# A change to a kernel

A Trainium2 kernel in raw Bass. Each change is traced through the code before it is run; then its result is given, and at the end why.

## The inputs

From the reference program:

~~~python
D_MODEL = 1024
BATCH = 1
SEQ = 1024
DEPTH = 1
MIX_WIDTH = D_MODEL
HEAD_DIM = 64
ATT_WIDTH = MIX_WIDTH // 2
ATT_HEADS = ATT_WIDTH // HEAD_DIM
IDX_HEADS = 4
IDX_DIM = HEAD_DIM
TOPK_MAX = 256
Q_BLOCK = 128
ROPE_THETA = 10000.0
INDEXER_SCALE = (IDX_HEADS ** -0.5) * (IDX_DIM ** -0.5)
SSD_WIDTH = MIX_WIDTH - ATT_WIDTH
SSD_HEAD_DIM = 64
SSD_HEADS = SSD_WIDTH // SSD_HEAD_DIM
SSD_GROUPS = 2
D_STATE = 64
CONV_WIDTH = 4
CONV_CH = SSD_WIDTH + 2 * SSD_GROUPS * D_STATE
CHUNK = 128
N_GROUPS_MOE = 4
EXPERTS_PER_GROUP = 4
N_EXPERTS = N_GROUPS_MOE * EXPERTS_PER_GROUP
TOP_K_IN_GROUP = 2
EXPERT_FF = 256
ALPHA = (2 * DEPTH) ** 0.25
BETA = (8 * DEPTH) ** -0.25
LN_EPS = 1e-5
IN_SPLIT_SIZES = (ATT_WIDTH, HEAD_DIM, HEAD_DIM, IDX_HEADS * IDX_DIM, IDX_DIM, IDX_HEADS, SSD_WIDTH, CONV_CH, SSD_HEADS)
IN_WIDTH = sum(IN_SPLIT_SIZES)
IN_SPLIT_POINTS = tuple(int(v) for v in np.cumsum(IN_SPLIT_SIZES)[:-1])
DEPTH_2 = 2
GRID_W = 64
NA_WIN_H = 8
NA_WIN_W = 16
def setup_inputs(seed=0):
    out = dict(first_inputs(seed))
    for name, value in second_inputs(seed + 1).items():
        if name != "x":
            out[name + "_2"] = value
    return out
def setup_inputs(seed=0):
    import zlib
    import numpy as np
    out = dict(_drawn_inputs(seed))
    spreads = {}
    factors = {'b_route_group': 5.802, 'b_route_expert': 5.144, 'swa_sink_2': 8.0, 'mla_q_norm_2': 2.681}
    for name, (base, spread) in spreads.items():
        noise = np.random.default_rng([zlib.crc32(name.encode()), seed]).standard_normal(out[name].shape)
        drawn = base * np.exp(spread * noise) if base else spread * noise
        out[name] = jnp.asarray(drawn.astype(out[name].dtype))
    for name, factor in factors.items():
        out[name] = (out[name] * factor).astype(out[name].dtype)
    return out
~~~

## The kernel

This version passes the check below. Parts that the changes do not touch are left out, as marked.

~~~python
from contextlib import ExitStack
import numpy as np
import concourse.bass as bass
from concourse import mybir
F32 = mybir.dt.float32
F32R = mybir.dt.float32r
U32 = mybir.dt.uint32
ALU = mybir.AluOpType
ACT = mybir.ActivationFunctionType
AX = mybir.AxisListType
P = 128
S = 1024
D = 1024
T = S // P
KD = D // P
HALF = 512
# ... lines 17 to 21 left out
TOPK = 256
# ... lines 23 to 25 left out
EXPERTS = 16
# ... lines 27 to 46 left out
CAP = 128
HIDE = -1e30
TAKEN = -3e38
BLOCKS = (2 * S - EXPERTS) // P + EXPERTS
class Book:
    def __init__(self, nc):
        self.nc = nc
        self.before = None
        self.count = 0
class Stage:
# ... lines 57 to 60 left out
    def __enter__(self):
        book = self.book
        nc = book.nc
        book.count += 1
        self.own = ExitStack()
        self.sems = [self.own.enter_context(nc.semaphore(f"{n}_{book.count}")) for n in self.names]
        self.opened = ExitStack()
        block = self.opened.enter_context(nc.Block(no_gpsimd_drain=False))
        old = book.before.sems if book.before else []
# ... lines 70 to 77 left out
    def __exit__(self, kind, value, trace):
# ... lines 79 to 85 left out
        if self.book.before:
            self.book.before.own.close()
        self.book.before = self
        return False
class Chain:
    def __init__(self, eng, sem):
        self.eng, self.sem, self.n = eng, sem, 0
    def step(self, ins):
        ins.then_inc(self.sem, 1)
        self.n += 1
        self.eng.wait_ge(self.sem, self.n)
def tile(t, size=P):
    return slice(t * size, (t + 1) * size)
def spread(ap, shape):
    return ap.unsqueeze(len(shape) - 1).broadcast_to(shape)
def turn(book, ps, ident, rows, turned, width, gain=None, meanwhile=()):
    nc = book.nc
    chunks = width // P
    groups = [(c, h) for c in range(chunks) for h in range(2)]
    with Stage(book, "turned_full", "read_by_act", "read_by_dve", meanwhile=meanwhile) as (block, full, by_act, by_dve):
        @block.tensor
        def _(pe):
            for g, (c, h) in enumerate(groups):
# ... lines 109 to 118 left out
        def _(act):
            for g, (c, h) in enumerate(groups):
# ... lines 121 to 128 left out
        def _(dve):
            for g, (c, h) in enumerate(groups):
# ... lines 131 to 138 left out
def root_mean_squares(book, rows, segments, eps, stats, junk, source=None, meanwhile=()):
# ... lines 140 to 143 left out
    with Stage(book, "rows_in0", "rows_in1", "rows_in2", "rows_in3", "squares", "means", "roots", "dve_steps",
# ... lines 145 to 152 left out
        def _(act):
            for t in range(T):
                if source is not None:
                    act.wait_ge(rows_in[t // 2], 16)
                for j, (a, b) in enumerate(segments):
                    if t * n + j >= 2:
                        act.wait_ge(squares, t * n + j - 1)
                    nc.scalar.activation(junk[:, (t * n + j) % 2, 0:b - a], rows[:, t, a:b], ACT.Square,
                                         accum_out=ss[:, t, j:j + 1]).then_inc(squares, 1)
# ... lines 162 to 165 left out
        def _(dve):
            chain = Chain(dve, steps)
            dve.wait_ge(squares, T * n)
            for j, (a, b) in enumerate(segments):
                ins = nc.vector.tensor_scalar(ss[:, :, j], ss[:, :, j], 1.0 / (b - a), eps, ALU.mult, ALU.add)
                if j == n - 1:
                    ins.then_inc(means, 1)
                else:
                    chain.step(ins)
            dve.wait_ge(roots, 1)
            chain.step(nc.vector.reciprocal(root, root))
            for t in range(T):
                for j, (a, b) in enumerate(segments):
                    nc.vector.tensor_scalar(rows[:, t, a:b], rows[:, t, a:b], root[:, t, j:j + 1], None, ALU.mult)
def layer_norm(book, rows, gain, shift, stats, after):
    nc = book.nc
    by_pool, by_dve = range(3), range(3, T)
    with ExitStack() as ctx, Stage(book, "moments", "roots", "dve_steps", "centred", "pool_gained",
# ... lines 184 to 186 left out
        bn = ctx.enter_context(nc.sbuf_tensor(f"bn{book.count}", [P, T, 2, 6], F32))
        mv = ctx.enter_context(nc.sbuf_tensor(f"mv{book.count}", [P, T, 2], F32))
# ... lines 189 to 191 left out
        def _(dve):
            chain = Chain(dve, steps)
            for t in range(T):
                for h in range(2):
                    ins = nc.vector.bn_stats(bn[:, t, h, :], rows[:, t, tile(h, HALF)])
            chain.step(ins)
            for t in range(T):
                ins = nc.vector.bn_aggr(mv[:, t, :], bn[:, t, :, :])
            chain.step(ins)
# ... lines 201 to 210 left out
            for n, t in enumerate(by_dve):
# ... lines 212 to 236 left out
def turn_split(book, ps, ident, rows, high, low, width, gain=None):
    nc = book.nc
    groups = [(c, h) for c in range(width // P) for h in range(2)]
    with Stage(book, "turned_full", "high_ready", "low_ready") as (block, full, high_ready, low_ready):
        @block.tensor
        def _(pe):
            for g, (c, h) in enumerate(groups):
# ... lines 244 to 249 left out
        def _(act):
            for g, (c, h) in enumerate(groups):
# ... lines 252 to 258 left out
        def _(dve):
            for g, (c, h) in enumerate(groups):
# ... lines 261 to 268 left out
def split_products(nc, out, pairs):
    terms = [t for lh, ll, rh, rl in pairs for t in ((lh, rh), (lh, rl), (ll, rh))]
    for n, (left, right) in enumerate(terms):
        last = nc.tensor.matmul(out, left, right, start=(n == 0), stop=(n == len(terms) - 1))
    return last
def rotate(book, ps, turner, cos, sin, raw, chunks, parts=P):
    nc = book.nc
    order, chunks = chunks, len(chunks)
    with ExitStack() as ctx, Stage(book, "turned_full", "cos_done", "sin_done", "rotated") as (
            block, full, cos_done, sin_done, rotated):
        by_cos = ctx.enter_context(nc.sbuf_tensor(f"by_cos{book.count}", [P, 2, S], F32))
        by_sin = ctx.enter_context(nc.sbuf_tensor(f"by_sin{book.count}", [P, 2, S], F32))
        @block.tensor
        def _(pe):
            for n in range(chunks):
                if n >= 4:
                    pe.wait_ge(sin_done, n - 3)
                for h in range(2):
                    last = nc.tensor.matmul(ps[0:parts, 2 * (n % 4) + h, :], turner[0:parts, 0:parts],
                                            raw[0:parts, order[n], tile(h, HALF)], start=True, stop=True)
                last.then_inc(full, 1)
        @block.gpsimd
        def _(pool):
            for n in range(chunks):
                if n >= 2:
                    pool.wait_ge(rotated, n - 1)
                nc.gpsimd.tensor_tensor(by_cos[0:parts, n % 2, :], raw[0:parts, order[n], :], cos[0:parts, :],
                                        ALU.mult).then_inc(cos_done, 1)
        @block.vector
        def _(dve):
            for n in range(chunks):
# ... lines 300 to 307 left out
                nc.vector.tensor_tensor(raw[0:parts, order[n], :], by_cos[0:parts, n % 2, :], by_sin[0:parts, n % 2, :],
                                        ALU.add).then_inc(rotated, 1)
def attend(book, ps, ident, items, scale, widest):
    nc = book.nc
    N = len(items)
    groups = [(n, j) for n, item in enumerate(items) for j in range((item["keys"] // P + 3) // 4)]
    count = [len([1 for m, _ in groups if m == n]) for n in range(N)]
    first = [sum(count[:n]) for n in range(N)]
    by_act = [items[n]["add"] is not None or g % 2 == 0 for g, (n, _) in enumerate(groups)]
    def copied(eng, act_copied, dve_copied, g):
        if by_act[g]:
            eng.wait_ge(act_copied, sum(by_act[:g + 1]))
        else:
            eng.wait_ge(dve_copied, g + 1 - sum(by_act[:g + 1]))
    with ExitStack() as ctx, Stage(
# ... lines 323 to 326 left out
        sb = lambda name, shape: ctx.enter_context(nc.sbuf_tensor(f"{name}{book.count}", shape, F32))
# ... lines 328 to 335 left out
        def raw(n, a=0, b=P):
            flat = ps[:, 2 * (n % 2):2 * (n % 2) + 2, :].rearrange("p a b -> p (a b)")
            return flat[a:b, 0:items[n]["keys"]]
        @block.tensor
        def _(pe):
            def score(n):
# ... lines 342 to 344 left out
                for a, b, q, k in item["scores"]:
                    for h in range((item["keys"] + BANK - 1) // BANK):
                        lo, hi = h * BANK, min((h + 1) * BANK, item["keys"])
# ... lines 348 to 350 left out
            score(0)
            score(1)
            for n, item in enumerate(items):
                pe.wait_ge(probs_ready, n + 1)
                chunks = item["keys"] // P
                for j in range(count[n]):
# ... lines 357 to 363 left out
                if n + 2 < N:
                    score(n + 2)
                if n >= 2:
                    pe.wait_ge(written, n - 1)
                for j in range(count[n]):
# ... lines 369 to 377 left out
        def _(act):
            def exponentials(n):
# ... lines 380 to 386 left out
                source = logits[:, n % 2, 0:item["keys"]] if item["add"] else raw(n)
                nc.scalar.activation(probs[:, n % 2, 0:item["keys"]], source, ACT.Exp, scale=scale,
                                     bias=less[:, s4], accum_out=total[:, s4]).then_inc(probs_ready, 1)
# ... lines 390 to 393 left out
            for n, item in enumerate(items):
                for j in range(count[n]):
                    g = first[n] + j
                    if by_act[g]:
# ... lines 398 to 400 left out
                        w = min(4, item["keys"] // P - 4 * j) * P
# ... lines 402 to 406 left out
        def _(dve):
            chain = Chain(dve, steps)
            def maxima(n):
# ... lines 410 to 416 left out
                if item["add"]:
                    for a, b, add in item["add"]:
                        ins = nc.vector.tensor_tensor_reduce(
                            logits[a:b, n % 2, 0:item["keys"]], raw(n, a, b), add, 1.0, -3e38, ALU.add, ALU.max,
                            m[a:b, :])
                        if b < P:
                            ins.then_inc(steps, 1)
                            chain.n += 1
                    chain.step(ins)
# ... lines 426 to 431 left out
            def write(n):
# ... lines 433 to 439 left out
                dve.wait_ge(values_used, first[n] + count[n])
# ... lines 441 to 444 left out
            for n, item in enumerate(items):
                for j in range(count[n]):
                    g = first[n] + j
                    if not by_act[g]:
# ... lines 449 to 451 left out
                        w = min(4, item["keys"] // P - 4 * j) * P
# ... lines 453 to 456 left out
def project_index(book, ps, A, xt, raw, small):
    nc = book.nc
    with ExitStack() as ctx, Stage(book, "x_in0", "x_in1", "w_in", "w_rows_in", "full", "read") as (
            block, x_in0, x_in1, w_in, w_rows_in, full, read):
        x_in = [x_in0, x_in1]
        wt = ctx.enter_context(nc.sbuf_tensor("wt_index", [P, len(INDEX_CHUNKS), KD, P], F32))
        wr = ctx.enter_context(nc.sbuf_tensor("wr_small", [P, KD, SMALL], F32))
# ... lines 464 to 480 left out
                    last.then_inc(full, 1)
                    g += 1
            pe.wait_ge(w_rows_in, 16)
            for t in range(T):
                if g >= 8:
                    pe.wait_ge(read, g - 7)
                for k in range(KD):
                    last = nc.tensor.matmul(ps[:, g % 8, 0:SMALL], xt[:, k, tile(t)], wr[:, k, :],
                                            start=(k == 0), stop=(k == KD - 1))
                last.then_inc(full, 1)
                g += 1
        @block.scalar
        def _(act):
            g = 0
            for h in range(2):
                for chunk in INDEX_CHUNKS:
                    act.wait_ge(full, g + 1)
                    nc.scalar.activation(raw[:, chunk, tile(h, HALF)], ps[:, g, :], ACT.Copy).then_inc(read, 1)
                    g += 1
            for t in range(T):
                act.wait_ge(full, g + 1)
                nc.scalar.activation(small[:, t, :], ps[:, g % 8, 0:SMALL], ACT.Copy).then_inc(read, 1)
# ... lines 503 to 525 stand in the diff
        w_in = [w_in0, w_in1, w_in2]
        sb = lambda name, shape: ctx.enter_context(nc.sbuf_tensor(name, shape, F32))
        wt = sb("wt", [P, M, KD, P])
        wz = wt[:, 0:4, :, :].rearrange("p m k c -> p (m k c)").rearrange("p (k w) -> p k w", w=ROWS_Z)
# ... lines 530 to 537 stand in the diff
            for n, (a, b) in enumerate(pieces):
                sp.dma_start(wt[:, a:b], A["w_turned"][:, a:b]).then_inc(w_in[n], 16)
            sp.wait_ge(projected, 8)
            sp.dma_start(wz, A["w_rows_z"]).then_inc(w_z_in, 16)
        @block.gpsimd
        def _(pool):
            nc.gpsimd.memset(xbc[:, :, 0:CONV - 1], 0.0).then_inc(edge_zero, 1)
        @block.tensor
        def _(pe):
            n = 0
            for what, i in order:
                if what == "project":
                    m, part = groups[i]
                    if i >= 4:
                        pe.wait_ge(kept, i - 3)
                    if m is None:
                        pe.wait_ge(w_z_in, 16)
                    else:
                        pe.wait_ge(w_in[piece_of[m]], 16)
                    for k in range(KD):
                        if m is None:
                            lhs, rhs = xt[:, k, tile(part)], wz[:, k, :]
# ... lines 560 to 563 left out
                    continue
                keys = (i + 1) * P
                for h in range(IDX_HEADS):
# ... lines 567 to 569 left out
                    for b in range((keys + BANK - 1) // BANK):
                        lo, hi = b * BANK, min((b + 1) * BANK, keys)
# ... lines 572 to 574 left out
                    n += 1
        @block.scalar
        def _(act):
            n = 0
            for what, i in order:
                if what == "project":
                    m, part = groups[i]
                    act.wait_ge(projected, i + 1)
                    out = z[:, part, :] if m is None else chunks[m][:, tile(part, HALF)]
                    nc.scalar.activation(out, ps[:, 4 + i % 4, :], ACT.Copy).then_inc(kept, 1)
                    continue
                keys = (i + 1) * P
                for h in range(IDX_HEADS):
                    act.wait_ge(full, n + 1)
                    if n >= 4:
                        act.wait_ge(scored, n - 3)
                    flat = ps[:, 2 * (n % 2):2 * (n % 2) + 2, :].rearrange("p a b -> p (a b)")
                    nc.scalar.activation(relu[:, n % 4, 0:keys], flat[:, 0:keys], ACT.Relu).then_inc(positive, 1)
                    n += 1
        @block.vector
        def _(dve):
            chain = Chain(dve, steps)
# ... lines 597 to 612 stand in the diff
                        ins = nc.vector.tensor_scalar(sc, relu[:, n % 4, 0:keys], iw[:, t, h:h + 1], None, ALU.mult)
                    else:
                        ins = nc.vector.scalar_tensor_tensor(out=sc, in0=relu[:, n % 4, 0:keys],
                                                             scalar=iw[:, t, h:h + 1], in1=sc, op0=ALU.mult,
                                                             op1=ALU.add)
                    ins.then_inc(scored, 1)
# ... lines 619 to 628 stand in the diff
            block, taps_in, steps, summed, done):
        taps = ctx.enter_context(nc.sbuf_tensor("taps", [P, XBC_CHUNKS, CONV], F32))
        bias = ctx.enter_context(nc.sbuf_tensor("conv_bias", [P, XBC_CHUNKS], F32))
        acc = ctx.enter_context(nc.sbuf_tensor("conv_acc", [P, 2, S], F32))
        @block.sync
        def _(sp):
            sp.dma_start(taps[:, :, :], A["conv_w"]).then_inc(taps_in, 16)
            sp.dma_start(bias[:, :], A["conv_b"]).then_inc(taps_in, 16)
        @block.vector
        def _(dve):
            chain = Chain(dve, steps)
            dve.wait_ge(taps_in, 32)
            for m in range(XBC_CHUNKS):
                if m >= 2:
                    dve.wait_ge(done, m - 1)
                a = acc[:, m % 2, :]
                chain.step(nc.vector.tensor_scalar(a, xbc[:, m, 0:S], taps[:, m, 0:1], None, ALU.mult))
                for j in range(1, CONV):
                    ins = nc.vector.scalar_tensor_tensor(out=a, in0=xbc[:, m, j:j + S], scalar=taps[:, m, j:j + 1],
                                                         in1=a, op0=ALU.mult, op1=ALU.add)
                    if j < CONV - 1:
                        chain.step(ins)
                ins.then_inc(summed, 1)
        @block.scalar
        def _(act):
            act.wait_ge(taps_in, 32)
            for m in range(XBC_CHUNKS):
                act.wait_ge(summed, m + 1)
                nc.scalar.activation(mixed[:, m, :], acc[:, m % 2, :], ACT.Silu,
                                     bias=bias[:, m:m + 1]).then_inc(done, 1)
def state_space(book, ps, A, ident, ones, mixed, small, z, ssd):
# ... lines 660 to 662 left out
    with ExitStack() as ctx:
        sb = lambda name, shape: ctx.enter_context(nc.sbuf_tensor(name, shape, F32))
# ... lines 665 to 683 left out
        with Stage(book, "consts_in", "full", "read", "exp_a", "exp_x", "one_more", "logged", "dt_ready",
# ... lines 685 to 730 left out
            def _(dve):
# ... lines 732 to 742 left out
                chain.step(nc.vector.tensor_scalar(cum[:, :, :], u2[:, :, :], 0.0, None, ALU.is_equal))
# ... lines 744 to 760 left out
        with Stage(book, "a_upto_ready", "spans_full", "spans_ready", "pairs_full", "pairs_ready", "x_ready",
# ... lines 762 to 766 left out
            sb = lambda name, shape: inner.enter_context(nc.sbuf_tensor(name, shape, F32))
# ... lines 768 to 822 left out
            def _(act):
                for c in range(T):
# ... lines 825 to 827 left out
                    for h in range(H):
                        ins = nc.scalar.activation(spans[:, h, :], ps[:, h // 4, tile(h % 4)], ACT.Exp,
                                                   bias=less_cum[:, c, h:h + 1])
                    ins.then_inc(spans_ready, 1)
# ... lines 832 to 852 left out
            def _(dve):
# ... lines 854 to 856 left out
                for c in range(T):
# ... lines 858 to 882 left out
                    if c >= 1:
                        for g in range(2):
                            part = slice(g * 256, (g + 1) * 256)
                            ins = nc.vector.tensor_tensor(heads(yo[:, part]), heads(ps[:, 5 + 2 * g, 0:256]),
                                                          spread(grown[:, c, g * G:(g + 1) * G], [P, G, HD]),
                                                          ALU.mult)
                        chain.step(ins)
# ... lines 890 to 893 left out
        with Stage(book, "gates", "gated", "squares", "means", "roots", "dve_steps") as (
                block, gates, gated, squares, means, roots, steps), ExitStack() as inner:
            junk = inner.enter_context(nc.sbuf_tensor("junk2_ssd", [P, HALF], F32))
            @block.scalar
            def _(act):
                for c in range(T):
                    nc.scalar.activation(z[:, c, :], z[:, c, :], ACT.Silu).then_inc(gates, 1)
                for c in range(T):
                    act.wait_ge(gated, c + 1)
                    nc.scalar.activation(junk[:, :], ssd[:, c, :], ACT.Square,
                                         accum_out=ss[:, c:c + 1]).then_inc(squares, 1)
# ... lines 905 to 921 left out
def mix_out(book, ps, weights, high, low, residual_scale, rows, source, after=None):
    nc = book.nc
    units = [(h, slice(4 * q, 4 * q + 4)) for h in range(2) for q in range(2)]
    with ExitStack() as ctx, Stage(book, "w_in0", "w_in1", "w_in2", "w_in3", "rows_in", "high_ready", "low_ready",
# ... lines 926 to 928 left out
        w = ctx.enter_context(nc.sbuf_tensor(f"w_mix{book.count}", [P, 2, 4, HALF], F32))
        w_high = ctx.enter_context(nc.sbuf_tensor(f"w_high{book.count}", [P, KD, D], F32R))
        w_low = ctx.enter_context(nc.sbuf_tensor(f"w_low{book.count}", [P, KD, D], F32R))
        @block.sync
        def _(sp):
            for u, (h, ks) in enumerate(units):
# ... lines 935 to 944 left out
        def _(act):
            for u, (h, ks) in enumerate(units):
# ... lines 947 to 961 left out
        def _(dve):
            for u, (h, ks) in enumerate(units):
# ... lines 964 to 976 left out
def route_one(book, ps, A, turned, picked, weights):
    nc = book.nc
    GR, PER = 4, 4
    W = GR + EXPERTS
    with ExitStack() as ctx, Stage(book, "w_in", "bias_in", "full", "shifted", "exps", "dve_steps") as (
            block, w_in, bias_in, full, shifted, exps, steps):
        sb = lambda name, shape: ctx.enter_context(nc.sbuf_tensor(name, shape, F32))
# ... lines 984 to 1017 left out
        def _(dve):
            chain = Chain(dve, steps)
            def first_of(out, values, top):
                chain.step(nc.vector.tensor_tensor(out[:, :, :], values, spread(top, [P, T, 4]), ALU.is_equal))
# ... lines 1022 to 1027 left out
            for t in range(T):
                dve.wait_ge(full, t + 1)
                ins = nc.vector.tensor_tensor(logit[:, t, :], ps[:, t, 0:W], bias[:, :], ALU.add)
            chain.step(ins)
            groups = logit[:, :, 0:GR]
            chain.step(nc.vector.tensor_reduce(m[:, :], groups, AX.X, ALU.max))
            nc.vector.tensor_tensor(b[:, :, :], groups, spread(m[:, :], [P, T, GR]), ALU.subtract).then_inc(shifted, 1)
            first_of(onehot, groups, m[:, :])
# ... lines 1036 to 1047 left out
            chain.step(nc.vector.scalar_tensor_tensor(out=tmp[:, :, :], in0=pick[:, :, :], scalar=HIDE,
# ... lines 1049 to 1057 left out
            for n, of_four in enumerate((pick, both)):
# ... lines 1059 to 1061 left out
def place_tokens(book, ps, A, picked, ones, slots, block_tokens, block_expert):
    nc = book.nc
    E = EXPERTS
    with ExitStack() as ctx, Stage(book, "consts_in", "counted_ready", "sums_full", "onehots_ready", "tokens_full",
                                   "dve_steps") as (block, consts_in, counted_ready, sums_full, onehots_ready,
                                                    tokens_full, steps):
        sb = lambda name, shape: ctx.enter_context(nc.sbuf_tensor(name, shape, F32))
        upto = sb("upto_p", [P, P])
        count = sb("count", [P, P])
# ... lines 1071 to 1073 left out
        before = sb("before", [P, T, E])
# ... lines 1075 to 1083 left out
        at = sb("at", [P, 2 * T])
# ... lines 1085 to 1095 left out
        def _(sp):
            for to, what in ((upto, A["upto"]), (count, A["count"]), (eights, A["eights"]), (token, A["token"])):
# ... lines 1098 to 1112 left out
        def _(dve):
# ... lines 1114 to 1121 left out
            chain.step(nc.vector.memset(before[:, 0, :], 0.0))
            for t in range(1, T):
                chain.step(tt(before[:, t, :], before[:, t - 1, :], totals[:, t - 1, :], ALU.add))
            chain.step(tt(n_e[:, :], before[:, T - 1, :], totals[:, T - 1, :], ALU.add))
            chain.step(tt(pos[:, :, :], inclusive, both[:, :, :], ALU.subtract))
            chain.step(tt(pos[:, :, :], pos[:, :, :], before[:, :, :], ALU.add))
            chain.step(tt(over[:, :, :], spread(n_e[:, :], [P, E, 8]), eights[:, :].unsqueeze(1).broadcast_to([P, E, 8]),
                          ALU.is_gt))
# ... lines 1130 to 1134 left out
            chain.step(tt(past[:, :, :], spread(count[:, 0:BLOCKS], [P, BLOCKS, E]),
                          ends[:, :].unsqueeze(1).broadcast_to([P, BLOCKS, E]), ALU.is_ge))
            chain.step(nc.vector.tensor_reduce(expert[:, :], past[:, :, :], AX.X, ALU.add))
            chain.step(ts(block_expert[:, :], expert[:, :], float(E - 1), None, ALU.min))
            for n in range(2):
                chain.step(tt(prod[:, n, :, :], picked[:, n, :, :], pos[:, :, :], ALU.mult))
            chain.step(nc.vector.tensor_reduce(at[:, :], flat2(prod[:, :, :, :]), AX.X, ALU.add))
# ... lines 1142 to 1145 left out
            chain.step(tt(ge[:, :, :], spread(at[:, :], [P, 2 * T, 7]),
                          eights[:, 1:8].unsqueeze(1).broadcast_to([P, 2 * T, 7]), ALU.is_ge))
            chain.step(nc.vector.tensor_reduce(q[:, :], ge[:, :, :], AX.X, ALU.add))
            chain.step(nc.vector.scalar_tensor_tensor(out=within[:, :], in0=q[:, :], scalar=-float(P), in1=at[:, :],
                                                      op0=ALU.mult, op1=ALU.add))
            chain.step(tt(blk[:, :], start[:, :], q[:, :], ALU.add))
            chain.step(nc.vector.scalar_tensor_tensor(out=slot[:, :], in0=blk[:, :], scalar=float(P),
                                                      in1=within[:, :], op0=ALU.mult, op1=ALU.add))
            nc.vector.tensor_copy(slots.rearrange("p a b -> p (a b)"), slot[:, :])
            chain.step(tt(hot_slot[:, :, :], count[:, :].unsqueeze(1).broadcast_to([P, 2 * T, P]),
                          spread(within[:, :], [P, 2 * T, P]), ALU.is_equal))
            chain.step(tt(hot_block[:, :, :], count[:, 0:BLOCKS].unsqueeze(1).broadcast_to([P, 2 * T, BLOCKS]),
                          spread(blk[:, :], [P, 2 * T, BLOCKS]), ALU.is_equal))
            for n in range(2):
                ins = tt(hot_block[:, n * T:(n + 1) * T, :], hot_block[:, n * T:(n + 1) * T, :],
                         spread(token[:, :], [P, T, BLOCKS]), ALU.mult)
                if n == 0:
                    chain.step(ins)
            ins.then_inc(onehots_ready, 1)
            dve.wait_ge(tokens_full, 1)
            nc.vector.tensor_copy(block_tokens[:, :], ps[:, 2, 0:BLOCKS])
def experts_one(book, ps, A, ident, block_tokens, block_expert):
# ... lines 1168 to 1170 left out
    with ExitStack() as ctx:
        sb = lambda name, shape, dt=F32: ctx.enter_context(nc.sbuf_tensor(name, shape, dt))
# ... lines 1173 to 1180 left out
        take_from = sb("take_from_1", [P, 1], U32)
        unit_sems = [f"unit{n}_in" for n in range(UNITS)]
        with Stage(book, *unit_sems, "x_turned", "x_read", "silu_done", "hid_ready", "hid_turned",
# ... lines 1184 to 1212 left out
            def _(pool):
                def gather(b, ready):
                    nc.gpsimd.tensor_copy(take_from[:, :], block_tokens[:, bass.ds(b, 1)]).then_inc(ready, 1)
                    pool.wait_ge(ready, 1)
                    pool.wait_ge(ready, 1 if isinstance(b, int) else b)
# ... lines 1218 to 1295 left out
def combine_one(book, A, slots, weights, rows):
    nc = book.nc
    with ExitStack() as ctx, Stage(book, "scaled", "added") as (block, scaled, added):
        part = ctx.enter_context(nc.sbuf_tensor("part", [P, 4, D], F32))
# ... lines 1300 to 1320 left out
def project_two(book, ps, A, layer, high, low, qk, rows_out):
    nc = book.nc
    TURNED, UNITS = 5, 8
    W = 2 * P
    with ExitStack() as ctx, Stage(book, "w_in", "high_ready", "low_ready", "full", "read") as (
            block, w_in, high_ready, low_ready, full, read):
        w = ctx.enter_context(nc.sbuf_tensor("w_unit", [P, KD * W], F32))
        w_high = ctx.enter_context(nc.sbuf_tensor("w_unit_high", [P, 2, KD * W], F32R))
        w_low = ctx.enter_context(nc.sbuf_tensor("w_unit_low", [P, 2, KD * W], F32R))
        mine = bass.ds(layer * P, P)
        groups = [(u, m, h) for u in range(TURNED) for m in range(2) for h in range(2)]
        groups += [(u, None, t) for u in range(TURNED, UNITS) for t in range(T)]
# ... lines 1333 to 1349 left out
        def _(pe):
            for g, (u, m, part) in enumerate(groups):
# ... lines 1352 to 1364 left out
        def _(act):
# ... lines 1366 to 1369 left out
            for g, (u, m, part) in enumerate(groups):
                if (g == 0 or groups[g - 1][0] != u) and u + 1 < UNITS:
# ... lines 1372 to 1379 left out
        def _(dve):
            for u in range(UNITS):
                if u >= 2:
                    dve.wait_ge(full, len([g for g in groups if g[0] <= u - 2]))
# ... lines 1384 to 1386 left out
def expand_latents(book, ps, A, layer, latents, k_rope, q, k, v):
    nc = book.nc
    H = MLA_HEADS
    with ExitStack() as ctx, Stage(book, "w_in", "full", "read", "shared") as (block, w_in, full, read, shared):
        wq = ctx.enter_context(nc.sbuf_tensor("w_uq", [P, 2, H * MLA_D], F32))
        wkv = ctx.enter_context(nc.sbuf_tensor("w_ukv", [P, 2 * H * HD], F32))
# ... lines 1393 to 1443 left out
def choose_tokens(book, ps, A, layer, ident, turned, gates, index, units):
    nc = book.nc
    rounds = CAP // 8
    with ExitStack() as ctx, Stage(book, "w_in", "full", "shifted", "exps", "aff_ready", "aff_turned", "dve_steps",
                                   "chosen", "slots_full", "units_in") as (
            block, w_in, full, shifted, exps, aff_ready, aff_turned, steps, chosen, slots_full, units_in):
        sb = lambda name, shape, dt=F32: ctx.enter_context(nc.sbuf_tensor(name, shape, dt))
# ... lines 1451 to 1455 left out
        best = sb("best_aff", [EXPERTS, CAP])
        where = sb("where", [EXPERTS, CAP], U32)
# ... lines 1458 to 1465 left out
        def _(pe):
# ... lines 1467 to 1477 left out
            nc.tensor.transpose(ps[:, 2, 0:EXPERTS], best[:, :], ident[0:EXPERTS, 0:EXPERTS])
# ... lines 1479 to 1484 left out
        def _(dve):
# ... lines 1486 to 1498 left out
            for r in range(rounds):
                top = best[:, 8 * r:8 * r + 8]
                chain.step(nc.vector.max(top, byexp[:, :]))
                nc.vector.max_index(where[:, 8 * r:8 * r + 8], top, byexp[:, :])
                chain.step(nc.vector.match_replace(byexp[:, :], top, byexp[:, :], -1.0))
# ... lines 1504 to 1517 left out
def unit_rows(ring, n):
    return ring[:, n % ring.shape[1], :].rearrange("p (k f) -> p k f", k=4 if n < UP_UNITS else 2)
def experts_two(book, ps, A, layer, taken_in, summed, ident, gain, gates, index, raw, rows_dram, sum_dram):
    nc = book.nc
    UP, RING, AHEAD = UP_UNITS, 6, 4
    with ExitStack() as ctx:
        sb = lambda name, shape, dt=F32: ctx.enter_context(nc.sbuf_tensor(name, shape, dt))
# ... lines 1525 to 1534 left out
        take_from = sb("take_from", [P, 1], U32)
        add_to = sb("add_to", [P, 1], U32)
# ... lines 1537 to 1539 left out
        with Stage(book, *unit_sems, "high_ready", "low_ready", "unit_used", "x_turned", "x_high_ready",
# ... lines 1541 to 1556 left out
            def _(pool):
                def gather(e, ready):
                    nc.gpsimd.tensor_copy(take_from[:, :], index[:, bass.ds(e, 1)]).then_inc(ready, 1)
                    pool.wait_ge(ready, 1)
                    pool.wait_ge(ready, 1 if isinstance(e, int) else e)
# ... lines 1562 to 1636 left out
            def _(act):
# ... lines 1638 to 1643 left out
                def high_x(e):
                    for h in range(2):
                        act.wait_ge(x_turned, 2 * e + h + 1)
                        for j in range(4):
                            c = 4 * h + j
                            ins = nc.scalar.activation(x_high[:, c, :], ps[:, h, tile(j)], ACT.Copy,
                                                       scale=gain[:, c:c + 1])
                        ins.then_inc(x_high_ready, 1)
# ... lines 1652 to 1681 left out
            def _(dve):
# ... lines 1683 to 1686 left out
                def low_x(e):
                    for h in range(2):
                        dve.wait_ge(x_high_ready, 2 * e + h + 1)
                        for j in range(4):
                            c = 4 * h + j
                            ins = nc.vector.scalar_tensor_tensor(out=x_low[:, c, :], in0=ps[:, h, tile(j)],
# ... lines 1693 to 1695 left out
                        ins.then_inc(x_low_ready, 1)
# ... lines 1697 to 1744 left out
def neighbourhood_items(qk, v, v_shifted, bias, out):
    items = []
    for t in range(T):
        for h in range(NA_HEADS):
            half = slice((h % 2) * HD, (h % 2 + 1) * HD)
            scores, add, values = [], [], []
            for j in range(2):
# ... lines 1752 to 1756 left out
                scores.append((a, b, q, k))
                dr = start - r + NA_H - 1
                add.append((a, b, bias[a:b, h, dr * GRID_W:(dr + NA_H) * GRID_W]))
                rows, first = (v, start // 2) if start % 2 == 0 else (v_shifted, (start - 1) // 2)
                values.append((a, b, [rows[:, first + c, h * HD:(h + 1) * HD] for c in range(4)]))
            items.append(dict(scores=scores, keys=NA_H * GRID_W, add=add, values=values,
                              out=out[:, t, h * HD:(h + 1) * HD], sink=None))
    return items
def sparse_items(raw, small, masks, moff, out):
    items = []
    for t in range(T):
        keys = (t + 1) * P
        for h in range(HEADS):
            half = slice((h % 2) * HD, (h % 2 + 1) * HD)
            items.append(dict(
                scores=[(0, P, raw[half, h // 2, tile(t)], raw[half, 6, 0:keys])], keys=keys,
                add=[(0, P, masks[:, moff[t]:moff[t] + keys])],
# ... lines 1774 to 1776 left out
def latent_items(q, k, v, out):
    return [dict(scores=[(0, P, q[0:MLA_D, h, tile(t)], k[0:MLA_D, h, :])], keys=S, add=None,
# ... lines 1779 to 1781 left out
def window_items(qk, v, band, sink, out):
    items = []
    for t in range(T):
        lo, hi = max(t - 1, 0), min(t + 1, T - 1)
        keys = (hi - lo + 1) * P
        at = (lo - t + 1) * P
        for h in range(SWA_HEADS):
            half = slice((h % 2) * HD, (h % 2 + 1) * HD)
            kv = h // (SWA_HEADS // 2)
            items.append(dict(
                scores=[(0, P, qk[half, 4 + h // 2, tile(t)], qk[half, 7 + kv, lo * P:(hi + 1) * P])], keys=keys,
                add=[(0, P, band[:, at:at + keys])],
# ... lines 1794 to 1796 left out
def block_one(book, ps, A, ident, ones, stats):
    nc = book.nc
    moff = [P * t * (t + 1) // 2 for t in range(T)]
    sb = lambda ctx, name, shape: ctx.enter_context(nc.sbuf_tensor(name, shape, F32))
    with ExitStack() as mid:
        heads_out = sb(mid, "heads_out", [P, T, D])
        ssd = heads_out[:, :, HALF:D]
        with ExitStack() as choice:
            raw = sb(choice, "raw", [P, ROPE_CHUNKS, S])
            small = sb(choice, "small", [P, T, SMALL])
            masks = sb(choice, "masks", [P, moff[T - 1] + S])
            with ExitStack() as early:
                xbc = sb(early, "xbc", [P, XBC_CHUNKS, S + CONV - 1])
                z = heads_out[:, :, 0:HALF]
                def rotate_chunks(chunks):
                    with ExitStack() as part:
                        turner = sb(part, f"turner_{book.count}", [P, P])
                        cos = sb(part, f"cos_{book.count}", [P, S])
                        sin = sb(part, f"sin_{book.count}", [P, S])
                        load(book, [(turner[:, :], A["turner64"]), (cos[:, :], A["cos64"]), (sin[:, :], A["sin64"])])
                        rotate(book, ps, turner, cos, sin, raw, chunks)
                with ExitStack() as projection:
# ... lines 1819 to 1821 left out
                    choose_keys(book, ps, A, xt, raw, small, xbc, z, masks, moff)
# ... lines 1823 to 1826 left out
            attend(book, ps, ident, sparse_items(raw, small, masks, moff, heads_out), HD ** -0.5, S)
        rows = heads_out
        with ExitStack() as part:
            high = part.enter_context(nc.sbuf_tensor("mix_high", [P, KD, S], F32R))
            low = part.enter_context(nc.sbuf_tensor("mix_low", [P, KD, S], F32R))
# ... lines 1832 to 1841 left out
        slots = mid.enter_context(nc.sbuf_tensor("slots", [P, 2, T], U32))
        block_tokens = mid.enter_context(nc.sbuf_tensor("block_tokens", [P, BLOCKS], U32))
        block_expert = mid.enter_context(nc.sbuf_tensor("block_expert", [P, BLOCKS], U32))
# ... lines 1845 to 1858 left out
def block_two(book, ps, A, ident, stats):
    nc = book.nc
    sb = lambda ctx, name, shape, dt=F32: ctx.enter_context(nc.sbuf_tensor(name, shape, dt))
# ... lines 1862 to 1869 left out
def layer_two(book, ps, A, layer, taken_in, summed, ident, stats, sb):
    nc = book.nc
    with ExitStack() as whole:
# ... lines 1873 to 1875 left out
        index = sb(whole, "slot_index", [P, EXPERTS], U32)
# ... lines 1877 to 1985 left out
def program(nc, A):
    with ExitStack() as ctx:
        ps = ctx.enter_context(nc.psum_tensor("ps", [P, 8, BANK], F32))
        ident = ctx.enter_context(nc.sbuf_tensor("ident", [P, P], F32))
        ones = ctx.enter_context(nc.sbuf_tensor("ones", [P, P], F32))
        stats = ctx.enter_context(nc.sbuf_tensor("stats", [P, 2, 3 * T], F32))
# ... lines 1992 to 2106 left out
~~~

## The check

Each version is built for the chip and then run in the instruction-level simulator with its race detector on. The run must end, and the outputs must be finite and agree with the reference within bounds. A version can fail by a data race, a semaphore race, a deadlock, NaN or inf, wrong values, a read of memory that it has not written, or a refusal by the build. The simulator fills memory that was never written with NaN and refuses most reads of bytes that still belong to an earlier tile.

## Change 1, to the kernel above

~~~diff
--- before.py
+++ after.py
@@ -503,23 +503,21 @@
                 g += 1
 def choose_keys(book, ps, A, xt, raw, small, xbc, z, masks, moff):
     nc = book.nc
-    rounds = TOPK // 8
     chunks = [raw[:, c, :] for c in OTHER_CHUNKS] + [xbc[:, c, CONV - 1:] for c in range(XBC_CHUNKS)]
     M = len(chunks)
     pieces = [(0, 3), (3, 7), (7, M)]
     piece_of = [n for n, (a, b) in enumerate(pieces) for _ in range(a, b)]
     groups = [(m, h) for m in range(M) for h in range(2)] + [(None, t) for t in range(T)]
-    before = {2: 0, 3: 0}
-    for t in range(4, T):
-        before[t] = len(groups) * sum(range(3, t)) // sum(range(3, T + 1))
     order = []
     done = 0
     for t in range(2, T):
-        while done < before[t]:
+        order.append(("scores", t))
+        if t >= 3:
             order.append(("project", done))
             done += 1
-        order.append(("scores", t))
     order += [("project", g) for g in range(done, len(groups))]
+    tiles = range(2, T)
+    NT = len(tiles)
     with ExitStack() as ctx, Stage(book, "causal_in", "w_in0", "w_in1", "w_in2", "w_z_in", "edge_zero", "projected",
                                    "kept", "full", "positive", "scored", "dve_steps") as (
             block, causal_in, w_in0, w_in1, w_in2, w_z_in, edge_zero, projected, kept, full, positive, scored, steps):
@@ -530,8 +528,12 @@
         causal = sb("causal", [P, P])
         iw = sb("iw", [P, T, IDX_HEADS])
         relu = sb("relu", [P, 4, S])
-        score = sb("score", [P, S])
-        best = sb("best", [P, 8])
+        sign = sb("sign", [P, NT])
+        less_wanted = sb("less_wanted", [P, NT])
+        found = sb("found", [P, NT])
+        edge = ctx.enter_context(nc.sbuf_tensor("edge", [P, NT], U32))
+        refused = ctx.enter_context(nc.sbuf_tensor("refused", [P, NT], U32))
+        bound = sb("bound", [P, NT])
         @block.sync
         def _(sp):
             sp.dma_start(causal[:, :], A["causal"]).then_inc(causal_in, 16)
@@ -597,16 +599,15 @@
             chain.step(nc.vector.tensor_scalar(iw[:, :, :], small[:, :, IW0:IW0 + IDX_HEADS], INDEXER_SCALE, None,
                                                ALU.mult))
             dve.wait_ge(causal_in, 16)
+            for t in range(2):
+                mask = masks[:, moff[t]:moff[t] + (t + 1) * P]
+                if t:
+                    nc.vector.memset(mask[:, 0:t * P], 0.0)
+                nc.vector.tensor_copy(mask[:, t * P:], causal[:, :])
+            score = [masks[:, moff[t]:moff[t] + (t + 1) * P] for t in tiles]
             n = 0
-            for t in range(T):
+            for sc, t in zip(score, tiles):
                 keys = (t + 1) * P
-                mask = masks[:, moff[t]:moff[t] + keys]
-                if t < 2:
-                    if t:
-                        nc.vector.memset(mask[:, 0:t * P], 0.0)
-                    nc.vector.tensor_copy(mask[:, t * P:keys], causal[:, :])
-                    continue
-                sc = score[:, 0:keys]
                 for h in range(IDX_HEADS):
                     dve.wait_ge(positive, n + 1)
                     if h == 0:
@@ -619,10 +620,53 @@
                     n += 1
                     dve.wait_ge(scored, n)
                 chain.step(nc.vector.tensor_tensor(sc[:, t * P:keys], sc[:, t * P:keys], causal[:, :], ALU.add))
-                for _ in range(rounds):
-                    chain.step(nc.vector.max(best[:, :], sc))
-                    chain.step(nc.vector.match_replace(sc, best[:, :], sc, TAKEN))
-                chain.step(nc.vector.tensor_scalar(mask, sc, TAKEN / 2, HIDE, ALU.is_ge, ALU.mult))
+            def col(ap, n):
+                return ap[:, n:n + 1]
+            flags = relu[:, :, :].rearrange("p a b -> p (a b)").bitcast(mybir.dt.bfloat16)
+            def count(op, edges, start):
+                for n, sc in enumerate(score):
+                    at = moff[tiles[n]] - moff[2]
+                    ins = nc.vector.tensor_scalar(flags[:, at:at + sc.shape[1]], sc,
+                                                  edges if isinstance(edges, float) else col(edges, n),
+                                                  start if isinstance(start, float) else col(start, n), op, ALU.add,
+                                                  accum_out=col(found, n))
+                chain.step(ins)
+            count(ALU.is_ge, 0.0, -float(TOPK))
+            chain.step(nc.vector.tensor_scalar(sign[:, :], found[:, :], 0.0, None, ALU.is_ge))
+            for n, t in enumerate(tiles):
+                width = (t + 1) * P
+                ins = nc.vector.tensor_scalar(col(less_wanted, n), col(sign, n), float(width - 2 * TOPK + 1),
+                                              -float(width - TOPK + 1), ALU.mult, ALU.add)
+            chain.step(ins)
+            chain.step(nc.vector.tensor_scalar(sign[:, :], sign[:, :], 2.0, -1.0, ALU.mult, ALU.add))
+            nc.vector.memset(edge[:, :].bitcast(F32), 2.0)
+            for n, sc in enumerate(score):
+                ins = nc.vector.tensor_scalar(sc, sc, col(sign, n), None, ALU.mult)
+            chain.step(ins)
+            for b in range(30, -1, -1):
+                count(ALU.is_ge, edge[:, :].bitcast(F32), less_wanted)
+                chain.step(nc.vector.tensor_scalar(refused[:, :], found[:, :], 0.0, float(1 << b), ALU.is_lt,
+                                                   ALU.mult))
+                if b:
+                    chain.step(nc.vector.scalar_tensor_tensor(out=edge[:, :], in0=refused[:, :], scalar=1 << (b - 1),
+                                                              in1=edge[:, :], op0=ALU.bitwise_xor,
+                                                              op1=ALU.bitwise_xor))
+                else:
+                    chain.step(nc.vector.tensor_tensor(edge[:, :], edge[:, :], refused[:, :], ALU.bitwise_xor))
+            chain.step(nc.vector.tensor_tensor(bound[:, :], edge[:, :].bitcast(F32), sign[:, :], ALU.mult))
+            for n, sc in enumerate(score):
+                width = sc.shape[1]
+                above, equal, place = (relu[:, j, 0:width] for j in range(3))
+                chain.step(nc.vector.tensor_scalar(sc, sc, col(sign, n), None, ALU.mult))
+                nc.vector.tensor_scalar(equal, sc, col(bound, n), None, ALU.is_equal)
+                chain.step(nc.vector.tensor_scalar(above, sc, col(bound, n), -float(TOPK), ALU.is_gt, ALU.add,
+                                                   accum_out=col(found, n)))
+                chain.step(nc.vector.tensor_scalar(col(found, n), col(found, n), -1.0, None, ALU.mult))
+                chain.step(nc.vector.tensor_tensor_scan(place, equal, equal, 0.0, ALU.add, ALU.max))
+                chain.step(nc.vector.scalar_tensor_tensor(out=equal, in0=place, scalar=col(found, n), in1=equal,
+                                                          op0=ALU.is_le, op1=ALU.mult))
+                chain.step(nc.vector.tensor_tensor(above, above, equal, ALU.add))
+                chain.step(nc.vector.tensor_scalar(sc, above, 0.0, HIDE, ALU.is_equal, ALU.mult))
 def convolve(book, A, xbc, mixed):
     nc = book.nc
     with ExitStack() as ctx, Stage(book, "taps_in", "dve_steps", "summed", "done") as (
~~~

### Trace

1. The diff, hunk by hunk.
 - `order`: `before` and `rounds` go. Scores for t=2..7 now carry one projection each from t=3, and the remaining projections follow. `tiles`=2..7, `NT`=6.
 - Buffers: `score` [P,1024] and `best` go. `sign`, `less_wanted`, `found`, `bound` (F32) and `edge`, `refused` (U32) arrive, all [P,6].
 - DVE start: masks for t=0,1 are written first. Scores now accumulate directly in `masks`.
 - DVE end: the max/match_replace rounds give way to a 31-bit search over float bit patterns, counting into `relu` viewed as bf16, then a tie-aware selection per tile.

2. Order. The list is s2, s3, p0, s4, p1, s5, p2, s6, p3, s7, p4, then p5 onward. PE and ACT walk the same list. For i=4, PE waits `kept` >= 1, which ACT gives at p0, earlier in its list. ACT's p0 waits `projected` >= 1, and PE emits p0 after s3. DVE takes no part in projections, and its long search starts only after its last `scored` increment, so the search cannot hold PE or ACT back. SP waits `projected` >= 8 before `wz` overwrites wt[:,0:4]. Groups 0..7 are exactly m=0..3, so their reads are complete. PE's z groups wait `w_z_in` 16, and SP's wait needs only groups before them. No cycle arises.

3. Score handshake. ACT writes slot n%4 after `scored` >= n-3. DVE waits `positive` n+1, accumulates, increments `scored` and waits on it. n runs 0..23. At n=4, ACT needs `scored` 1, given by DVE's n=0. At n=23 it needs 20, given by n=19. The PSUM waits on PE for scores are left out of the print and are not edited.

4. Score space. `masks` is moff[7]+1024 = 3584+1024 = 4608 columns. Tile 2 starts at 384 and has 384 columns, so tile 3 starts at 768 = moff[3]. The slices abut without overlap. Tiles 0 and 1 occupy 0..383, so their unstepped memset and copies meet nothing later in this stage. `sc[:, t*P:keys]` for t=7 is 896..1023 of 1024. In bounds.

5. Can `flags` collide with ACT's relu writes? The view is 4096 F32 = 8192 bf16 columns. The largest end is (3584-384)+1024 = 4224. DVE has waited `positive` >= 24, so every ACT write is complete, and its own last relu read is closed by `dve.wait_ge(scored, n)` with n=24. ACT writes only `raw`, `xbc` and `z` after that. Closed.

6. The counts. `count(ALU.is_ge, 0.0, -float(TOPK))` issues six instructions, each with its own flags span and found column. One step follows on the last. The Trainium skill states that VectorE queues are strict FIFO, and the consumer sits behind the wait for the last increment. `bn_stats` loops have the same shape, but what matters is that no two of the six touch the same bytes. The meaning required of `accum_out` is sum of flags plus scalar2, with the add as reduction. The Trainium skill does not say how the operand seeds it. Both here and in `above`, whose output is later used as 0/1, the code uses that meaning consistently. This is a residual uncertainty.

7. Sign logic. With at least 256 scores >= 0, found >= 0 and sign=1. Then less_wanted = (w-511)-(w-255) = -256. With sign=0 it is -(w-255), the rank of the same element from the other end: the 256th largest of w is the (w-255)th largest after negation. For w=384: -129. The causal -1e30 entries become +1e30 there and are counted at the top, which that rank includes. `sign` becomes ±1 only after the stepped less_wanted loop. Each `sc` is then multiplied by it, after the earlier counts have been waited for.

8. Bit search. memset 2.0 gives 0x40000000, bit 30. At b=30 a refusal gives refused=2^30, exact in fp32 and within U32. Then `(refused ^ 2^29) ^ edge` clears bit 30 and sets bit 29. Acceptance leaves 0x60000000. At a middle trip, b=15, the same happens with 2^15 and 2^14. At b=0 the tensor_tensor clears bit 0 on refusal. Could a trial edge be NaN? That needs 0x7F800000 accepted, but the largest value is 1e30 (0x7149F2CA), so 0x78000000 is refused first. Could the threshold be zero? Every trial is refused and edge ends 0, for which the count is already known sufficient. Each of the three instructions per round is stepped, so the read-after-write on `found`, `refused` and `edge` is covered.

9. Operand legality. Two pointer scalars in `count` are both F32 (edge through bitcast, less_wanted), meeting the shared-dtype rule. The bitwise operations take U32 tensors. The skill's DVE page states that in raw-bit mode an immediate is a raw 32-bit pattern, and `1 << (b-1)` is passed as an int, fitting that. How the builder encodes an int there is not printed. The flags output is bf16 holding 0/1, while the accumulator target is F32, so the sum is not kept in low precision. All operands are in SBUF at partition 0, so no quadrant mismatch.

10. Selection. `bound` = edge × sign restores the original value exactly, and multiplying `sc` by ±1 again restores scores. `equal` and `above` write relu slots 1 and 0. They read the same `sc`, and the step on `above` closes both. found = (number above) - 256, then negated: the ties still wanted. The scan gives max(equal+state, equal), the running number of ties. `place <= found` keeps the earliest ties. `above` + kept equals 0 exactly for refused keys, which become HIDE; the rest become zero. Exactly 256 keys stay, as the removed 32 rounds of 8 chose. Tile 2's first row has 257 causal keys, so no hidden key must be picked.

11. Reuse across iterations. The next tile writes slots 0..2 only after the final stepped read of `above`. width 1024 fits a slot. `found` columns are rewritten only after a step. All new small tensors are written before read: `found` by count, `refused` by tensor_scalar, `edge` by memset, which the stepped multiply loop behind it in the queue covers.

12. Space. About 4.1 KB per partition of `score` and `best` goes away, and 144 bytes come in. Removed waits were only those around `best` and the shared `score`, neither of which remains.

13. Weighing. No ordering gap, bounds error or arithmetic fault appears. The riskiest new access is `flags` over `relu`, closed by `dve.wait_ge(positive, n + 1)` and `dve.wait_ge(scored, n)` at n=24. What is left is the accumulator seed and the integer immediate, failing as wrong values or a refusal if at all. The forecast is a pass.

Verdict before the run: it passes the check (chance of passing: 83 in 100).

### Result

The version passed the check. It also gave the right result on a Trainium2 chip.

## Why change 1 passed

A near version failed with a data race:

~~~text
RaceCondition: Single-core race (core 0)
READ(edge) without proper synchronization with prior op WRITE(edge) which is DVE instruction #61, but this READ is only synchronized with DVE instructions through #60.
Prior Instruction I-949 : DVE Memset out=[dt.float32@edge_set:[[6, 128], [1, 6]]] mode=Const constant=1073741824 
[cut]
~~~

From that version to this one:

~~~diff
--- before.py
+++ after.py
@@ -640,7 +640,7 @@
             chain.step(ins)
             chain.step(nc.vector.tensor_scalar(sign[:, :], sign[:, :], 2.0, -1.0, ALU.mult, ALU.add))
+            nc.vector.memset(edge[:, :].bitcast(F32), 2.0)
             for n, sc in enumerate(score):
                 ins = nc.vector.tensor_scalar(sc, sc, col(sign, n), None, ALU.mult)
-            nc.vector.memset(edge[:, :].bitcast(F32), 2.0)
             chain.step(ins)
             for b in range(30, -1, -1):
~~~

The fragile place is the start of the bit search. The first `count(ALU.is_ge, edge[:, :].bitcast(F32), less_wanted)` reads `edge` as a pointer scalar, and the memset that fills it has no increment of its own. Here `nc.vector.memset(edge[:, :].bitcast(F32), 2.0)` stands before the six multiplies. `chain.step(ins)` puts its increment on the last multiply and waits for it, so that wait also covers the earlier memset.

In the near version the memset stood between the multiplies and `chain.step(ins)`. `ins` still named the last multiply, so the wait did not reach the memset. The message says so: the write is DVE instruction #61, and the read is synchronized only through #60. Its constant 1073741824 is 0x40000000, the bits of 2.0. The reader is likely the first `tensor_scalar` of that `count`; the cut message does not name it.

The rule that decides the case is that a wait covers the instruction carrying the increment and those before it on VectorE, not one issued after it. The code and the message show this. A skill page adds that the DRAIN does not make a same-engine read-after-write safe. A `[P,1]` scalar operand read straight after its `tensor_reduce` producer was stale on trn2. The near version on a chip: not run.

The trace in hindsight. The forecast was right. Step 11 decided it: "`edge` by memset, which the stepped multiply loop behind it in the queue covers". Step 13 called `flags` over `relu` the riskiest access; that access is closed as stated, but the near fault lay at `edge`.

Step 8 is false in "Each of the three instructions per round is stepped": a round issues eight instructions, six in `count` and two after it, with three steps. The ordering it concludes still holds, since the step sits on the last of the six.

Steps 6 and 9 left open the accumulator seed from scalar2 and the encoding of `1 << (b - 1)`. The pass in the simulator and the right result on the chip settle both for these forms. Step 3 left the PE waits for scores on lines left out.

To carry over. When one `chain.step(ins)` is meant to cover a group of VectorE instructions, check that `ins` is the last of them in program order. A memset placed after `ins` and read as a pointer scalar just after the wait is not covered.
